# Parallel local attention and state-space mixer with modulated normalisation and gated merge

A Trainium2 kernel in raw Bass, and a series of changes to it. Each change is traced through the code, then its result is given.

The kernel normalises and modulates the tokens in 16 blocks of 128, projects them to eight kinds of features kept in DRAM scratch, prepares scan decays, runs an attention and a state-space mixer side by side, and merges both through gated projections. The large projections split each float32 operand into a high and a low part and sum three matmuls in PSUM. In `mixers`, 64 units run through mostly double-buffered slots, with each engine working up to two units ahead by means of `ahead`. In `merge`, 64 tiles in eight passes alternate between two slots. Inside a stage, cross-engine order comes from explicit semaphores: producers increment on completion and consumers wait for a count, mostly one derived from the unit or tile index.

## The inputs

The reference program's inputs, by name, type and shape:

~~~text
x: float32 [1, 2048, 1024]
c: float32 [1, 1024]
w_ada: float32 [1, 1024, 3072]
b_ada: float32 [1, 3072]
norm_w: float32 [1, 1024]
w_in: float32 [1, 1024, 9760]
q_norm_w: float32 [1, 64]
k_norm_w: float32 [1, 64]
rel_bias: float32 [32, 16]
sinks: float32 [1, 16]
conv_w: float32 [1, 4, 3072]
conv_b: float32 [1, 3072]
dt_bias: float32 [1, 32]
a_log: float32 [1, 32]
d_skip: float32 [1, 32]
ssm_norm_w: float32 [1, 2048]
w_attn_proj: float32 [1, 1024, 1024]
w_ssm_proj: float32 [1, 2048, 1024]
w_out: float32 [1, 1024, 1024]
~~~

## The kernel

This version passes the check below. Parts that the changes do not touch are left out, as marked.

~~~python
import math
from contextlib import ExitStack
import numpy as np
import concourse.bass as bass
from concourse import mybir
F32, F32R, U32 = mybir.dt.float32, mybir.dt.float32r, mybir.dt.uint32
ALU, ACT, AX = mybir.AluOpType, mybir.ActivationFunctionType, mybir.AxisListType.X
P = 128
D = 1024
S = 2048
KT = D // P
H, KV, HD = 16, 4, 64
GRP = H // KV
SW, SH, SG, SN = 2048, 32, 4, 128
R = SH // SG
CW = 4
NBLK = S // P
EPS = 1e-6
NEG = -1e30
BUCKETS, MAXDIST = 32, 128
MM = 512
C_Q = 0
C_K = C_Q + H * HD
C_V = C_K + KV * HD
C_ZA = C_V + KV * HD
C_ZM = C_ZA + H * HD
C_XBC = C_ZM + SW
XBC = SW + 2 * SG * SN
C_DT = C_XBC + XBC
C_G = C_DT + SH
KINDS = [("plain", C_DT, 1, "dt"), ("plain", C_V, 2, "v"), ("norm", C_K, 2, "k"), ("norm", C_Q, 8, "q"),
         ("silu", C_ZA, 8, "za"), ("silu", C_ZM, 16, "zm"), ("conv", C_XBC, 24, "xbc"), ("gate", C_G, 16, "g")]
NTILES = sum(k[2] for k in KINDS)
# ... lines 34 to 41 left out
def exists(n):
    return not isinstance(n, int) or n >= 0
def pairs(eng, count, body):
    for b in range(2):
        body(b, b, 0)
    with eng.Fori(1, count // 2) as i:
        for b in range(2):
            body(2 * i + b, b, i)
def dram_ap(t, offset, ap):
    return bass.AP(tensor=t.tensor, offset=offset, ap=ap)
def build(nc, a, out):
    scratch = {n: nc.dram_tensor("scr_" + n, (c * P, S), F32, kind="Internal").ap()
               for _, _, c, n in KINDS}
    scratch["attn"] = nc.dram_tensor("scr_attn", (D, S), F32, kind="Internal").ap()
    scratch["y"] = nc.dram_tensor("scr_y", (SW, S), F32, kind="Internal").ap()
    scratch["m"] = nc.dram_tensor("scr_m", (D, S), F32, kind="Internal").ap()
    scratch["rs"] = nc.dram_tensor("scr_rs", (SW // P, S), F32, kind="Internal").ap()
    scratch["rowcum"] = nc.dram_tensor("scr_rowcum", (NBLK * SH, P), F32, kind="Internal").ap()
    scratch["bias"] = nc.dram_tensor("scr_bias", (H, 2 * P), F32, kind="Internal").ap()
    with ExitStack() as ctx:
        def sb(n, s, d=F32):
            return ctx.enter_context(nc.sbuf_tensor(n, s, d))
# ... lines 64 to 74 left out
        with ExitStack() as hctx:
            h = [hctx.enter_context(nc.sbuf_tensor(n, [P, KT, S], F32R)) for n in ("h_hi", "h_lo")]
            normalise(nc, a, k, h)
            project(nc, a, scratch, k, h)
        with ExitStack() as dctx:
            dec = {n: dctx.enter_context(nc.sbuf_tensor("dec_" + n, [P, NBLK * SH], F32))
# ... lines 81 to 84 left out
class Stage:
# ... lines 86 to 91 left out
    def sb(self, n, s, d=F32):
        return self.ctx.enter_context(self.nc.sbuf_tensor(f"{self.name}_{n}", s, d))
    def ps(self, n, s):
        return self.ctx.enter_context(self.nc.psum_tensor(f"{self.name}_psum_{n}", s, F32))
    def sem(self, n):
        return self.ctx.enter_context(self.nc.semaphore(f"{self.name}_{n}"))
    def block(self):
        return self.ctx.enter_context(self.nc.Block())
def setup(nc, a, scratch, k):
    with Stage(nc, "setup") as st:
# ... lines 102 to 118 left out
        NSMALL, CONSTS = 11, 17
        @blk.sync
        def _(sp):
            sp.dma_start(ccol[:, :], a["c"]).then_inc(small, 16)
            for j in range(KT):
                if j >= 2:
                    sp.wait_ge(accd, j - 1)
                sp.dma_start(wada[:, j % 2, :], a["w_ada"][0, j * P:(j + 1) * P, :]).then_inc(wsem[j % 2], 16)
# ... lines 127 to 158 left out
        def _(pool):
            made = [0]
            def const(ins):
                made[0] += 1
                ins.then_inc(consts, 1)
                pool.wait_ge(consts, made[0])
            def select(t, keep, coefficients, fill):
                base, part, col = coefficients
                const(nc.gpsimd.affine_select(out=t[:, :], in_=t[:, :], compare_op=keep, fill=fill, base=base,
                                              pattern=[[col, P]], channel_multiplier=part))
            const(pool.memset(k["eps"][:, :], EPS))
            const(pool.memset(flip[:, :], 0.0))
            select(flip, ALU.not_equal, (1 - P, 1, 1), 1.0)
            const(pool.memset(k["ones"][:, :], 1.0))
            const(pool.memset(k["ident"][:, :], 0.0))
            select(k["ident"], ALU.not_equal, (0, 1, -1), 1.0)
            const(pool.memset(k["triu"][:, :], 1.0))
            select(k["triu"], ALU.is_ge, (0, -1, 1), 0.0)
            const(pool.memset(k["tril"][:, :], 1.0))
            select(k["tril"], ALU.is_gt, (0, 1, -1), 0.0)
            const(pool.memset(k["neg"][:, :], 0.0))
            select(k["neg"], ALU.is_ge, (0, 1, -1), NEG)
            const(pool.memset(k["negcur"][:, :], NEG))
            select(k["negcur"], ALU.is_ge, (0, 1, -1), 0.0)
            const(pool.memset(k["headones"][:, :], 0.0))
            for hh in range(P // HD):
                const(pool.memset(k["headones"][hh * HD:(hh + 1) * HD, hh * HD:(hh + 1) * HD], 1.0))
            assert made[0] == CONSTS
        @blk.tensor
        def _(pe):
            pe.wait_ge(onesem, 32)
            nc.tensor.matmul(pb[:, :], rel[:, :], onehot[:, :], start=True, stop=True).then_inc(brp, 1)
            pe.wait_ge(bld, 16)
            pe.wait_ge(consts, CONSTS)
            for g in range(H * P // MM):
                hs = slice(g * MM // P, (g + 1) * MM // P)
                last = nc.tensor.matmul(pf[:, hs, :], flip[:, :], skew[:, hs, :], start=True, stop=True)
            last.then_inc(flipped, 1)
            pe.wait_ge(accd, KT)
            for m in range(3 * KT):
                last = nc.tensor.matmul(pm[:, m:m + 1], acc[:, m * P:(m + 1) * P], k["ones"][:, 0:1], start=True, stop=True)
            last.then_inc(modp, 1)
# ... lines 201 to 224 left out
            nc.vector.tensor_tensor(mod[:, :], pm[:, 0:3 * KT], bada[:, :], ALU.add).then_inc(modd, 1)
            dve.wait_ge(modd, 1)
            nc.vector.tensor_copy(k["hshift"][:, :], mod[:, 0:KT])
            nc.vector.scalar_tensor_tensor(k["hscale"][:, :], mod[:, KT:2 * KT], 1.0, nw[:, :], ALU.add, ALU.mult)
            nc.vector.tensor_scalar(k["gate"][:, :], mod[:, 2 * KT:3 * KT], 0.5, None, ALU.mult).then_inc(fin, 1)
            dve.wait_ge(fin, 1)
def normalise(nc, a, k, h):
    h_hi, h_lo = h
    with Stage(nc, "norm") as st:
        x = st.sb("x", [P, 2, D]); xn = st.sb("xn", [P, 2, D]); h32 = st.sb("h32", [P, 2, D])
        ss = st.sb("ss", [P, 2]); root = st.sb("root", [P, 2]); rstd = st.sb("rstd", [P, 2])
        tp = st.ps("tp", [P, 2, D])
        x_loaded = [st.sem("x0_loaded"), st.sem("x1_loaded")]
# ... lines 238 to 241 left out
        def _(sp):
            def load(t, b, j):
                if exists(t - 2):
                    sp.wait_ge(x_normed, t - 1)
                sp.dma_start(x[:, b, :], a["x"][0, bass.ds(t * P, P), :]).then_inc(x_loaded[b], 16)
            pairs(sp, NBLK, load)
        @blk.scalar
        def _(act):
            def norm(t, b, j):
                act.wait_ge(x_loaded[b], 16 * j + 16)
                if exists(t - 2):
                    act.wait_ge(transposed, t - 1)
                nc.scalar.activation(xn[:, b, :], x[:, b, :], ACT.Square, accum_out=ss[:, b:b + 1]).then_inc(squares, 1)
                act.wait_ge(squares, t + 1)
                nc.scalar.activation(root[:, b:b + 1], ss[:, b:b + 1], ACT.Sqrt, bias=k["eps"][:, :], scale=1.0 / D).then_inc(rooted, 1)
                act.wait_ge(rstd_made, t + 1)
                nc.scalar.activation(xn[:, b, :], x[:, b, :], ACT.Copy, scale=rstd[:, b:b + 1]).then_inc(x_normed, 1)
                act.wait_ge(h_made, t + 1)
                nc.scalar.activation(h_hi[:, :, bass.ds(t * P, P)],
                                     h32[:, b, :].rearrange("p (k t) -> p k t", k=KT), ACT.Copy).then_inc(hi_made, 1)
            pairs(act, NBLK, norm)
        @blk.tensor
        def _(pe):
            def turn(t, b, j):
                pe.wait_ge(x_normed, t + 1)
                if exists(t - 2):
                    pe.wait_ge(scaled, t - 1)
                for kk in range(KT):
                    last = nc.tensor.transpose(tp[:, b, kk * P:(kk + 1) * P], xn[:, b, kk * P:(kk + 1) * P], k["ident"][:, :])
                last.then_inc(transposed, 1)
            pairs(pe, NBLK, turn)
        @blk.vector
        def _(dve):
            def split(t, b, j):
                dve.wait_ge(rooted, t + 1)
                nc.vector.reciprocal(rstd[:, b:b + 1], root[:, b:b + 1]).then_inc(rstd_made, 1)
                dve.wait_ge(transposed, t + 1)
                hv = h32[:, b, :].rearrange("p (k t) -> p k t", k=KT)
                nc.vector.tensor_tensor(hv, tp[:, b, :].rearrange("p (k t) -> p k t", k=KT),
                                        k["hscale"][:, :, None].to_broadcast([P, KT, P]), ALU.mult).then_inc(scaled, 1)
                dve.wait_ge(scaled, t + 1)
                nc.vector.tensor_tensor(hv, hv, k["hshift"][:, :, None].to_broadcast([P, KT, P]), ALU.add).then_inc(h_made, 1)
                dve.wait_ge(hi_made, t + 1)
                nc.vector.tensor_tensor(h_lo[:, :, bass.ds(t * P, P)], hv, h_hi[:, :, bass.ds(t * P, P)],
                                        ALU.subtract).then_inc(lo_made, 1)
            pairs(dve, NBLK, split)
            dve.wait_ge(lo_made, NBLK)
def project(nc, a, scratch, k, h):
    h_hi, h_lo = h
    with Stage(nc, "proj") as st:
        raw = st.sb("raw", [P, 2, KT, P])
        w_hi = [st.sb(f"w_hi{b}", [P, KT, P], F32R) for b in range(2)]
# ... lines 294 to 301 left out
        blk = st.block()
        def tiles(eng, body):
            n0 = 0
            for kind, col, count, name in KINDS:
# ... lines 306 to 318 left out
        def _(sp):
            def load(n, b, j, kind, col, name, e):
                if exists(n - 2):
                    sp.wait_ge(lo_made, n - 1)
                sp.dma_start(raw[:, b, :, :], a["w_in_" + name][bass.ds(e, 1)].rearrange("o p k c -> (o p) k c")).then_inc(w_loaded[b], 16)
            tiles(sp, load)
        @blk.tensor
        def _(pe):
            def product(n, b, j, kind, col, name, e):
                pe.wait_ge(lo_made, n + 1)
                if exists(n - 2):
                    pe.wait_ge(u_made, n - 1)
                for kk in range(KT):
                    for step, (wv, hv) in enumerate(((w_hi[b], h_hi), (w_hi[b], h_lo), (w_lo[b], h_hi))):
                        for c in range(S // MM):
                            last = nc.tensor.matmul(acc[:, b, c * MM:(c + 1) * MM], wv[:, kk, :], hv[:, kk, c * MM:(c + 1) * MM],
                                                    start=(kk == 0 and step == 0), stop=(kk == KT - 1 and step == 2))
                last.then_inc(multiplied, 1)
                if kind == "norm":
                    pe.wait_ge(squared, e + (before[name] + 1))
                    for c in range(S // MM):
                        last = nc.tensor.matmul(acc[:, b, c * MM:(c + 1) * MM], k["headones"][:, :], u[:, c * MM:(c + 1) * MM],
                                                start=True, stop=True)
                    last.then_inc(summed, 1)
            tiles(pe, product)
        @blk.scalar
        def _(act):
            def high(b, j):
                act.wait_ge(w_loaded[b], 16 * j + 16)
                nc.scalar.activation(w_hi[b][:, :, :], raw[:, b, :, :], ACT.Copy).then_inc(hi_made, 1)
            def finish(n, b, j, kind, col, name, e):
                if not (isinstance(n, int) and n == NTILES - 1):
# ... lines 351 to 380 left out
        def _(dve):
            def low(n, b):
                dve.wait_ge(hi_made, n + 1)
                if exists(n - 2):
                    dve.wait_ge(multiplied, n - 1)
                nc.vector.tensor_tensor(w_lo[b][:, :, :], raw[:, b, :, :], w_hi[b][:, :, :], ALU.subtract).then_inc(lo_made, 1)
# ... lines 387 to 410 left out
            BEGUN = {x[3]: sum(y[2] for y in order[:i]) for i, x in enumerate(order)}
# ... lines 412 to 416 left out
def decays(nc, scratch, k, dec):
    NCH = NBLK * SH
    TERMS = 8
# ... lines 420 to 427 left out
        def _(sp):
            sp.dma_start(dtt[:, :], scratch["dt"][0:SH, :]).then_inc(loaded, 16)
            sp.wait_ge(done, 1)
            sp.dma_start(scratch["rowcum"].rearrange("(m p) l -> p m l", p=P), rows[:, :, :]).then_inc(stored, 16)
            sp.wait_ge(stored, 16)
        @blk.tensor
        def _(pe):
            pe.wait_ge(biased, 1)
            for c in range(NBLK):
                last = nc.tensor.transpose(pt[:, c * SH:(c + 1) * SH], dtt[:, c * P:(c + 1) * P], k["ident"][0:SH, 0:SH])
            last.then_inc(turned, 1)
            pe.wait_ge(cumulated, 1)
            nc.tensor.matmul(pc[:, :], k["triu"][:, :], dta[:, :], start=True, stop=True)
            nc.tensor.matmul(pe_[:, :], k["ones"][:, :], dta[:, :], start=True, stop=True)
            for m in range(4):
                last = nc.tensor.matmul(pr[:, m, :], dta[:, m * P:(m + 1) * P], k["triu"][:, :], start=True, stop=True)
            last.then_inc(turned, 1)
        @blk.scalar
        def _(act):
            act.wait_ge(v1, 2)
            nc.scalar.activation(u[:, :], u[:, :], ACT.Exp, scale=-1.0).then_inc(a1, 1)
            act.wait_ge(turned, 2)
            nc.scalar.activation(dec["chunk"][:, :], pe_[:, :], ACT.Exp).then_inc(a1, 1)
            act.wait_ge(v1, 3 + 4 + TERMS + 3)
            nc.scalar.activation(dec["toend"][:, :], w[:, :], ACT.Exp).then_inc(a1, 1)
            act.wait_ge(a1, 3)
# ... lines 454 to 486 left out
def mixers(nc, scratch, k, dec):
    assert KV == SG
    G = SG
    XT = R * HD // P
    PAIRS = GRP // 2
    UNITS = 2 * G
    TURNS = NBLK // 2
    with Stage(nc, "mix") as st:
# ... lines 495 to 519 left out
        A_LOADS, S_LOADS = 4 * 16, 3 * 16
# ... lines 521 to 534 left out
        def ahead(i, m, by):
            return i + (m + by) // UNITS, (m + by) % UNITS
        def steps(eng, step):
            for m in range(UNITS):
                step(0, m, UNITS)
            with eng.Fori(1, TURNS - 1) as i:
                for m in range(UNITS):
                    step(i, m, UNITS)
            for m in range(UNITS):
                step(TURNS - 1, m, UNITS - 1 - m)
        def heads(t):
            return t.rearrange("q (half pair) k -> q half pair k", half=2)
        def loads(b, i, m):
            return i * (UNITS // 2) + (m // 2 + 1)
        @blk.sync
        def _(sp):
# ... lines 551 to 566 left out
            def load_gate(i, m):
                g, b, s = m % G, m % 2, m // G
                sp.dma_start(za[:, b, :, :], scratch["za"][g * GRP * HD:(g + 1) * GRP * HD, bass.ds((i * 2 + s) * P, P)]
                             .rearrange("(c p) t -> p c t", p=P)).then_inc(za_loaded[b], 16)
            def step(i, m, left):
                n, g, b, s = i * UNITS + m, m % G, m % 2, m // G
                t = bass.ds((i * 2 + s) * P, P)
                if left >= 2:
                    sp.wait_ge(v_turned, n + 1)
                    sp.wait_ge(seg_exp, n + 1)
                    sp.wait_ge(c_scaled, n + 1)
                    load_first(*ahead(i, m, 2))
                sp.wait_ge(ready, 1)
                sp.wait_ge(gated, n + 1)
                sp.dma_start(scratch["attn"][g * GRP * HD:(g + 1) * GRP * HD, t].rearrange("(c p) t -> p c t", p=P), o[:, b, :, :]).then_inc(o_stored[b], 16)
                if left >= 2:
                    load_gate(*ahead(i, m, 2))
                sp.wait_ge(z_gated, n + 1)
                sp.dma_start(scratch["y"][g * R * HD:(g + 1) * R * HD, t].rearrange("(c p) t -> p c t", p=P), y[:, b, :, :]).then_inc(y_stored[b], 16)
                if left >= 2:
                    load_scan_gate(*ahead(i, m, 2))
# ... lines 588 to 599 left out
            for b in range(2):
                sp.wait_ge(o_stored[b], 16 * NBLK * G // 2)
                sp.wait_ge(y_stored[b], 16 * NBLK * G // 2)
        @blk.tensor
        def _(pe):
            def scores(i, m):
                n, g, b, s = i * UNITS + m, m % G, m % 2, m // G
                pe.wait_ge(a_loaded[b], A_LOADS * loads(b, i, m))
                if exists(n - 1):
                    if exists(n - 1 - G):
# ... lines 610 to 621 left out
            def prepare(i, m):
                n, b = i * UNITS + m, m % 2
                pe.wait_ge(s_loaded[b], S_LOADS * loads(b, i, m))
                if exists(n - 1):
                    pe.wait_ge(masked, n)
                nc.tensor.matmul(p_cb[:, 0, :], bt[:, b, :], ct[:, b, :], start=True, stop=True).then_inc(cb_made, 1)
                if exists(n - 1):
                    pe.wait_ge(xdt_made, n)
                pe.wait_ge(x_loaded[b], 16 * loads(b, i, m))
                for c in range(XT):
                    last = nc.tensor.transpose(p_xt[:, c, :], xt[:, m % 4, c, :], k["ident"][:, :])
                last.then_inc(x_turned, 1)
                if exists(n - 2):
                    pe.wait_ge(state_new, n + (G - 1))
                elif exists(n - 1):
                    pe.wait_ge(b_copied, n)
                    pe.wait_ge(v_made, n)
                nc.tensor.transpose(b_psum, bt[:, b, :], k["ident"][:, :]).then_inc(b_turned, 1)
                nc.tensor.transpose(v_psum, vt[:, b, :], k["ident"][0:HD, 0:HD]).then_inc(v_turned, 1)
            def turn_p(i, m):
                n, b = i * UNITS + m, m % 2
                pe.wait_ge(normalised, n + 1)
                if exists(n - 1):
                    pe.wait_ge(p_copied, n)
                for h in range(GRP):
                    last = nc.tensor.transpose(p_pt[:, h, :], sc[:, b, h, :], k["ident"][:, :])
                last.then_inc(p_turned, 1)
            def outputs(i, m, more):
                n, g, b = i * UNITS + m, m % G, m % 2
                pe.wait_ge(xdt_made, n + 1)
# ... lines 652 to 654 left out
                if exists(n - 1):
                    pe.wait_ge(skipped, n)
                for r in range(R):
                    to = p_y[HD * (r % 2):HD * (r % 2) + HD, r // 2, :]
                    nc.tensor.matmul(to, xdt[:, b, r, :], seg[:, b, r, :], start=True, stop=False)
                    last = nc.tensor.matmul(to, state[g][:, r, :], cx[:, b, r, :], start=False, stop=True)
                last.then_inc(y_made, 1)
                pe.wait_ge(b_copied, n + (2 if more else 1))
                pe.wait_ge(v_made, n + (2 if more else 1))
                pe.wait_ge(xend_made, n + 1)
                nc.tensor.matmul(p_st[:, :, :], btok[:, b, :], xend[:, b, :, :], start=True, stop=True).then_inc(states_made, 1)
            def weigh(i, m):
                n, g, s = i * UNITS + m, m % G, m // G
# ... lines 668 to 674 left out
                    to = p_av[HD * half:HD * half + HD, 0:PAIRS, :]
                    hs = slice(PAIRS * half, PAIRS * half + PAIRS)
                    last = nc.tensor.matmul(to, vals[g][s][:, :], pcur[:, hs, :], start=True, stop=not both)
                    if both:
                        last = nc.tensor.matmul(to, vals[g][1 - s][:, :], pprev[:, hs, :], start=False, stop=True)
                last.then_inc(weighed, 1)
            def norm(i, m, after):
                n = i * UNITS + m
                pe.wait_ge(y_added, n + 1)
                pe.wait_ge(masked, n + 1 + after)
                nc.tensor.matmul(p_sums[:, m // G, m % G, bass.ds(i, 1)], ysum[:, :], k["ones"][:, 0:1], start=True, stop=True).then_inc(y_summed, 1)
            def step(i, m, left):
                turn_p(i, m)
                outputs(i, m, left)
                weigh(i, m)
                if exists(i * UNITS + m - 1):
                    norm(*ahead(i, m, -1), 2 if left else 1)
                if left >= 2:
                    scores(*ahead(i, m, 2))
                    prepare(*ahead(i, m, 2))
# ... lines 695 to 700 left out
            pe.wait_ge(rstd_made, 1)
            nc.tensor.transpose(p_cb[0:NBLK * G, 0, :], rs[:, :], k["ident"][:, :]).then_inc(rs_turned, 1)
        @blk.scalar
        def _(act):
            def copies(i, m):
                n, g, b, s = i * UNITS + m, m % G, m % 2, m // G
                act.wait_ge(v_turned, n + 1)
                nc.scalar.activation(vals[g][s][:, :], v_psum, ACT.Copy).then_inc(v_made, 1)
                act.wait_ge(b_turned, n + 1)
                nc.scalar.activation(btok[:, b, :], b_psum, ACT.Copy).then_inc(b_copied, 1)
            def exponentials(i, m):
                n, g, b, s = i * UNITS + m, m % G, m % 2, m // G
                act.wait_ge(s_loaded[b], S_LOADS * loads(b, i, m))
                if exists(n - 2):
                    act.wait_ge(y_made, n - 1)
# ... lines 716 to 734 left out
            def square(i, m):
                n, b = i * UNITS + m, m % 2
                act.wait_ge(z_gated, n + 1)
                if exists(n - 1):
                    act.wait_ge(y_added, n)
                nc.scalar.activation(ysq[:, :, :], y[:, b, :, :], ACT.Square).then_inc(squared, 1)
            def step(i, m, left):
                n, b = i * UNITS + m, m % 2
                act.wait_ge(p_turned, n + 1)
                if exists(n - 1):
                    act.wait_ge(cur_made, n)
                nc.scalar.activation(probs[:, :, :], p_pt[:, :, :], ACT.Copy).then_inc(p_copied, 1)
                if exists(n - 1):
                    square(*ahead(i, m, -1))
                if left:
                    exponentials(*ahead(i, m, 1))
                    probabilities(*ahead(i, m, 1))
                if left >= 2:
                    copies(*ahead(i, m, 2))
# ... lines 754 to 758 left out
            square(TURNS - 1, UNITS - 1)
            act.wait_ge(y_summed, NBLK * G)
            act.wait_ge(masked, NBLK * G)
            nc.scalar.activation(logs[:, :], p_cb[:, 2, 0:NBLK * G], ACT.Ln, bias=k["eps"][:, :], scale=1.0 / (R * HD)).then_inc(logged, 1)
            act.wait_ge(logged, 1)
            nc.scalar.activation(rs[:, :], logs[:, :], ACT.Exp, scale=-0.5).then_inc(rstd_made, 1)
            act.wait_ge(rs_turned, 1)
            nc.scalar.activation(rs_rows[:, :], p_cb[0:NBLK * G, 0, :], ACT.Copy).then_inc(rs_copied, 1)
        @blk.gpsimd
        def _(pool):
# ... lines 769 to 790 left out
            def sum_squares(i, m):
                n = i * UNITS + m
                pool.wait_ge(squared, n + 1)
                nc.gpsimd.tensor_tensor(ysq[:, 0:XT // 2, :], ysq[:, 0:XT // 2, :], ysq[:, XT // 2:XT, :], ALU.add).then_inc(halved, 1)
                pool.wait_ge(halved, n + 1)
                if exists(n - 1):
                    pool.wait_ge(y_summed, n)
                nc.gpsimd.tensor_tensor(ysum[:, :], ysq[:, 0, :], ysq[:, 1, :], ALU.add).then_inc(y_added, 1)
            def decay(i, m):
                n, g, s = i * UNITS + m, m % G, m // G
                pool.wait_ge(ready, 1)
                pool.wait_ge(y_made, n + 1)
                nc.gpsimd.tensor_tensor(state[g][:, :, :], state[g][:, :, :],
                                        dec["chunk"][:, bass.ds((i * 2 + s) * SH + g * R, R)][:, :, None].to_broadcast([P, R, HD]),
                                        ALU.mult).then_inc(decayed, 1)
            def step(i, m, left):
                masks(i, m)
                if exists(i * UNITS + m - 1):
                    sum_squares(*ahead(i, m, -1))
                if left:
                    end_inputs(*ahead(i, m, 1))
                decay(i, m)
            end_inputs(0, 0)
            steps(pool, step)
            sum_squares(TURNS - 1, UNITS - 1)
            pool.wait_ge(y_added, NBLK * G)
        @blk.vector
        def _(dve):
            def scan_inputs(i, m):
                n, g, b, s = i * UNITS + m, m % G, m % 2, m // G
                dve.wait_ge(cb_made, n + 1)
                nc.vector.tensor_tensor(cbm[:, b, :], p_cb[:, 0, :], k["triu"][:, :], ALU.mult).then_inc(masked, 1)
                dve.wait_ge(x_turned, n + 1)
                if exists(n - 2):
                    dve.wait_ge(xend_made, n - 1)
                    dve.wait_ge(y_made, n - 1)
                nc.vector.tensor_tensor(xdt[:, b, :, :], p_xt[:, :, :].rearrange("p c (h d) -> p (c h) d", d=HD),
                                        dec["dt"][:, bass.ds((i * 2 + s) * SH + g * R, R)][:, :, None].to_broadcast([P, R, HD]), ALU.mult).then_inc(xdt_made, 1)
            def maxima(i, m):
                n, g, b, s = i * UNITS + m, m % G, m % 2, m // G
# ... lines 831 to 849 left out
                nc.vector.tensor_scalar(nmx[:, b, :], mx[:, b, :], -1.0, None, ALU.mult).then_inc(negated, 1)
                nc.vector.tensor_tensor(esv, sink, mxv, ALU.subtract).then_inc(sink_shifted, 1)
            def denominators(i, m):
                n, b = i * UNITS + m, m % 2
                dve.wait_ge(exp_made, n + 1)
                dve.wait_ge(sink_exp, n + 1)
                nc.vector.tensor_tensor(den[:, b, :], den[:, b, :], es[:, b, :], ALU.add).then_inc(denominated, 1)
                dve.wait_ge(denominated, n + 1)
                nc.vector.reciprocal(rden[:, b, :], den[:, b, :]).then_inc(inverted, 1)
            def scaled(i, m):
                n, b = i * UNITS + m, m % 2
                dve.wait_ge(row_exp, n + 1)
                nc.vector.tensor_tensor(cx[:, b, :, :], cx[:, b, :, :], ct[:, b, None, :].to_broadcast([P, R, P]), ALU.mult).then_inc(c_scaled, 1)
                dve.wait_ge(seg_exp, n + 1)
                dve.wait_ge(masked, n + 1)
                nc.vector.tensor_tensor(seg[:, b, :, :], seg[:, b, :, :], cbm[:, b, None, :].to_broadcast([P, R, P]), ALU.mult).then_inc(m_made, 1)
            def skip(i, m):
                n, g, b = i * UNITS + m, m % G, m % 2
                dve.wait_ge(y_made, n + 1)
                dve.wait_ge(x_loaded[b], 16 * loads(b, i, m))
                if exists(n - 2):
                    dve.wait_ge(squared, n - 1)
                    dve.wait_ge(y_stored[b], 16 * (i * (UNITS // 2) + m // 2))
                for c in range(XT):
                    last = nc.vector.scalar_tensor_tensor(y[:, b, c, :], xt[:, m % 4, c, :], k["dskip"][:, g * XT + c:g * XT + c + 1], p_y[:, c, :],
                                                          ALU.mult, ALU.add)
                last.then_inc(skipped, 1)
            def new_state(i, m):
                n, g = i * UNITS + m, m % G
                dve.wait_ge(states_made, n + 1)
                dve.wait_ge(decayed, n + 1)
                nc.vector.tensor_tensor(state[g][:, :, :], state[g][:, :, :], p_st[:, :, :], ALU.add).then_inc(state_new, 1)
            def gate(i, m):
                n, b = i * UNITS + m, m % 2
                dve.wait_ge(weighed, n + 1)
                dve.wait_ge(za_loaded[b], 16 * loads(b, i, m))
                if exists(n - 2):
                    dve.wait_ge(o_stored[b], 16 * (i * (UNITS // 2) + m // 2))
                nc.vector.tensor_tensor(o[:, b, :, :], p_av[:, 0:PAIRS, :], za[:, b, :, :], ALU.mult).then_inc(gated, 1)
            def gate_scan(i, m):
                n, b = i * UNITS + m, m % 2
                dve.wait_ge(skipped, n + 1)
                dve.wait_ge(zm_loaded[b], 16 * loads(b, i, m))
                nc.vector.tensor_tensor(y[:, b, :, :], y[:, b, :, :], zt[:, b, :, :], ALU.mult).then_inc(z_gated, 1)
            def step(i, m, left):
                if left:
                    scan_inputs(*ahead(i, m, 1))
                    maxima(*ahead(i, m, 1))
                skip(i, m)
                new_state(i, m)
                gate(i, m)
                if left:
                    denominators(*ahead(i, m, 1))
                    scaled(*ahead(i, m, 1))
                gate_scan(i, m)
            for g in range(G):
                nc.vector.memset(state[g][:, :, :], 0.0).then_inc(state_new, 1)
            nc.vector.tensor_tensor(bias_cur[:, :, :], k["bias"][:, :, :], k["neg"][:, None, :].to_broadcast([P, H, P]), ALU.add).then_inc(ready, 1)
            nc.vector.tensor_tensor(bias_prev[:, :, :], k["bias"][:, :, :], k["negcur"][:, None, :].to_broadcast([P, H, P]), ALU.add).then_inc(ready, 1)
            dve.wait_ge(state_new, G)
            dve.wait_ge(ready, 2)
            scan_inputs(0, 0)
            maxima(0, 0)
            denominators(0, 0)
            scaled(0, 0)
            steps(dve, step)
            dve.wait_ge(state_new, G + NBLK * G)
def merge(nc, a, scratch, k, out):
    HALF = S // 2
    PASSES = [(half, what) for half in range(2) for what in ("attn", "y0", "y1")] + [(0, "out"), (1, "out")]
    NJ = D // P
    TT = HALF // P
    LAST = NJ * len(PASSES) - 1
    PART = {"y0": 0, "y1": KT}
    normed_before = [KT * sum(w in PART for _, w in PASSES[:p]) for p in range(len(PASSES) + 1)]
    with Stage(nc, "merge") as st:
# ... lines 926 to 943 left out
        blk = st.block()
        weight = {"attn": a["w_attn_proj"], "y0": a["w_ssm_proj_0"], "y1": a["w_ssm_proj_1"], "out": a["w_out"]}
        source = {"attn": scratch["attn"], "y0": scratch["y"][0:D, :], "y1": scratch["y"][D:2 * D, :], "out": scratch["m"]}
        OUT0 = NJ * sum(w != "out" for _, w in PASSES)
        def tiles(eng, body):
            for p in range(len(PASSES)):
                lo, hi = (1 if p == 0 else 0), NJ // 2 - (1 if p == len(PASSES) - 1 else 0)
                n0 = NJ * p
                if lo:
                    for b in range(2):
                        body(b, b, 0, p, b)
                with eng.Fori(lo, hi) as i:
                    for b in range(2):
                        body(2 * i + (n0 + b), b, i + n0 // 2, p, 2 * i + b)
                if hi < NJ // 2:
                    for b in range(2):
                        body(LAST - 1 + b, b, LAST // 2, p, NJ - 2 + b)
        @blk.sync
        def _(sp):
            def chunk(c, b, h, p, j):
                half, what = PASSES[p]
                if exists(c - 2):
                    sp.wait_ge(a_lo_made, c - 1)
                sp.dma_start(a_raw[:, b, :], source[what][bass.ds(j * P, P), half * HALF:(half + 1) * HALF]).then_inc(a_loaded[b], 16)
                if what in PART:
                    rs = scratch["rs"][PART[what]:PART[what] + KT, half * HALF:(half + 1) * HALF][bass.ds(j, 1), :]
                    sp.dma_start(rs_row[:, b, :], rs.to_broadcast([P, HALF])).then_inc(rs_loaded[b], 16)
            def load(n, b, h, p, j):
                half, what = PASSES[p]
                cols = slice(half * HALF, (half + 1) * HALF)
                row = j * P if isinstance(j, int) else sp.snap(j * P)
                if exists(n - 2):
                    sp.wait_ge(w_lo_made, n - 1)
                sp.dma_start(raw[:, b, :, :], weight[what][bass.ds(j, 1)].rearrange("o p k c -> (o p) k c")).then_inc(w_loaded[b], 16)
                if p + 1 < len(PASSES):
                    if PASSES[p + 1][1] == "out":
                        for bb in range(2):
                            sp.wait_ge(stored[bb], 16 * (NJ // 2) * (3 * (PASSES[p + 1][0] + 1)))
                    chunk(n + KT, b, h + KT // 2, p + 1, j)
                if what in ("y0", "y1"):
                    sp.wait_ge(stored[b], 16 * (h - 3))
                if what == "out":
                    sp.wait_ge(a_lo_made, KT)
                if exists(n - 2):
                    sp.wait_ge(res_made, n - 1)
                if what == "out":
                    sp.dma_start(side[:, b, :].rearrange("p (t c) -> p t c", c=P),
                                 a["x"][0, cols, bass.ds(row, P)].rearrange("(t p) c -> p t c", p=P)).then_inc(side_loaded[b], 16)
                else:
                    g0 = 0 if what == "attn" else D
                    sp.dma_start(side[:, b, :], scratch["g"][g0:g0 + D][bass.ds(row, P), cols]).then_inc(side_loaded[b], 16)
                if what in ("y0", "y1"):
                    sp.dma_start(prev[:, b, :], scratch["m"][bass.ds(row, P), cols]).then_inc(prev_loaded[b], 16)
            for b in range(2):
                chunk(b, b, 0, 0, b)
            with sp.Fori(1, KT // 2) as i:
                for b in range(2):
                    chunk(2 * i + b, b, i, 0, 2 * i + b)
            tiles(sp, load)
        @blk.gpsimd
        def _(pool):
            def store(n, b, h, p, j):
                half, what = PASSES[p]
                pool.wait_ge(res_made, n + 1)
                if what == "out":
                    pool.dma_start(out[0, half * HALF:(half + 1) * HALF, bass.ds(j * P, P)].rearrange("(t p) c -> p t c", p=P),
                                   res[:, b, :].rearrange("p (t c) -> p t c", c=P)).then_inc(stored[b], 16)
                else:
                    pool.dma_start(scratch["m"][bass.ds(j * P, P), half * HALF:(half + 1) * HALF], res[:, b, :]).then_inc(stored[b], 16)
            tiles(pool, store)
            for b in range(2):
                pool.wait_ge(stored[b], 16 * (LAST + 1) // 2)
        @blk.tensor
        def _(pe):
            def product(n, b, h, p, j):
                half, what = PASSES[p]
                s = p % 2
                pe.wait_ge(w_lo_made, n + 1)
                pe.wait_ge(a_lo_made, KT * (p + 1))
                if exists(n - 2):
                    pe.wait_ge(res_made, n - 1)
                for kk in range(KT):
                    for step, (wv, av) in enumerate(((w_hi[b], a_hi[s]), (w_hi[b], a_lo[s]), (w_lo[b], a_hi[s]))):
                        for c in range(HALF // MM):
                            last = nc.tensor.matmul(acc[:, b, c * MM:(c + 1) * MM], wv[:, kk, :], av[:, kk, c * MM:(c + 1) * MM],
                                                    start=(kk == 0 and step == 0), stop=(kk == KT - 1 and step == 2))
                last.then_inc(multiplied, 1)
                if what == "out":
                    pe.wait_ge(out_gated, n - (OUT0 - 1))
                    for t in range(TT):
                        last = nc.tensor.transpose(tok[:, b, t, :], prev[:, b, t * P:(t + 1) * P], k["ident"][:, :])
                    last.then_inc(turned, 1)
            tiles(pe, product)
        @blk.scalar
        def _(act):
            def high_w(b, h):
                act.wait_ge(w_loaded[b], 16 * h + 16)
                nc.scalar.activation(w_hi[b][:, :, :], raw[:, b, :, :], ACT.Copy).then_inc(w_hi_made, 1)
            def high_a(c, b, h, p, j):
                if PASSES[p][1] in PART:
                    act.wait_ge(a_normed, c - (KT * p - normed_before[p] - 1))
                else:
                    act.wait_ge(a_loaded[b], 16 * h + 16)
                nc.scalar.activation(a_hi[p % 2][:, bass.ds(j, 1), :], a_raw[:, b, None, :], ACT.Copy).then_inc(a_hi_made, 1)
            def step(n, b, h, p, j):
                if not (isinstance(n, int) and n == LAST):
                    if exists(n - 1):
                        act.wait_ge(multiplied, n)
                    high_w(1 - b, h + b)
                if p + 1 < len(PASSES):
                    high_a(n + KT, b, h + KT // 2, p + 1, j)
                if PASSES[p][1] == "out":
                    act.wait_ge(multiplied, n + 1)
                    nc.scalar.activation(prev[:, b, :], acc[:, b, :], ACT.Copy, scale=k["gate"][:, bass.ds(j, 1)]).then_inc(out_gated, 1)
            for b in range(2):
                high_a(b, b, 0, 0, b)
            with act.Fori(1, KT // 2) as i:
                for b in range(2):
                    high_a(2 * i + b, b, i, 0, 2 * i + b)
            high_w(0, 0)
            tiles(act, step)
        @blk.vector
        def _(dve):
            def low_w(n, b):
                dve.wait_ge(w_hi_made, n + 1)
                if exists(n - 2):
                    dve.wait_ge(multiplied, n - 1)
                nc.vector.tensor_tensor(w_lo[b][:, :, :], raw[:, b, :, :], w_hi[b][:, :, :], ALU.subtract).then_inc(w_lo_made, 1)
            def low_a(c, b, h, p, j):
                dve.wait_ge(a_hi_made, c + 1)
                nc.vector.tensor_tensor(a_lo[p % 2][:, bass.ds(j, 1), :], a_raw[:, b, None, :], a_hi[p % 2][:, bass.ds(j, 1), :], ALU.subtract).then_inc(a_lo_made, 1)
            def norm_a(c, b, h, p, j):
                if PASSES[p][1] not in PART:
# ... lines 1077 to 1080 left out
                nc.vector.scalar_tensor_tensor(a_raw[:, b, :], a_raw[:, b, :], k["ssmw"][:, part:part + KT][:, bass.ds(j, 1)], rs_row[:, b, :],
                                               ALU.mult, ALU.mult).then_inc(a_normed, 1)
            def step(n, b, h, p, j):
                what = PASSES[p][1]
                if not (isinstance(n, int) and n == LAST):
                    low_w(n + 1, 1 - b)
                if p + 1 < len(PASSES):
                    norm_a(n + KT, b, h + KT // 2, p + 1, j)
                    low_a(n + KT, b, h + KT // 2, p + 1, j)
                dve.wait_ge(side_loaded[b], 16 * h + 16)
                if exists(n - 2):
                    dve.wait_ge(stored[b], 16 * h)
                if what == "out":
                    dve.wait_ge(turned, n - (OUT0 - 1))
                    nc.vector.tensor_tensor(res[:, b, :], tok[:, b, :, :].rearrange("p t c -> p (t c)"), side[:, b, :], ALU.add).then_inc(res_made, 1)
                    return
                dve.wait_ge(multiplied, n + 1)
                if what == "attn":
                    nc.vector.tensor_tensor(res[:, b, :], acc[:, b, :], side[:, b, :], ALU.mult).then_inc(res_made, 1)
                    return
                nc.vector.tensor_tensor(res[:, b, :], acc[:, b, :], side[:, b, :], ALU.mult).then_inc(gated, 1)
                seen = NJ * (1 + PASSES[p][0])
                dve.wait_ge(gated, n - (seen - 1))
                dve.wait_ge(prev_loaded[b], 16 * (h - (seen // 2 - 1)))
                nc.vector.tensor_tensor(res[:, b, :], res[:, b, :], prev[:, b, :], ALU.add).then_inc(res_made, 1)
# ... lines 1106 to 1133 left out
def kernel(**inputs):
# ... lines 1135 to 1138 left out
    for name, v in layouts({n: np.asarray(v) for n, v in inputs.items()}).items():
        arrays["in_" + name] = v
        aps[name] = nc.dram_tensor("in_" + name, v.shape, mybir.dt.from_np(v.dtype), kind="ExternalInput").ap()
    out = nc.dram_tensor("out", (1, S, D), F32, kind="ExternalOutput").ap()
# ... lines 1143 to 1146 left out
~~~

## The check

Each version is built for the chip and then run in the instruction-level simulator with its race detector on. The run must end, and the outputs must be finite and agree with the reference within bounds. A version can fail by a data race (a PSUM bank conflict among them), a semaphore race, a deadlock, NaN or inf, wrong values, a read of memory that it has not written, or a refusal by the build. The simulator fills memory that was never written with NaN and refuses most reads of bytes that still belong to an earlier tile.

## Change 1, to the kernel above

~~~diff
--- before.py
+++ after.py
@@ -947,11 +947,11 @@
         OUT0 = NJ * sum(w != "out" for _, w in PASSES)
         def tiles(eng, body):
             for p in range(len(PASSES)):
-                lo, hi = (1 if p == 0 else 0), NJ // 2 - (1 if p == len(PASSES) - 1 else 0)
                 n0 = NJ * p
+                lo, hi = (1 if n0 in (0, OUT0) else 0), NJ // 2 - (1 if p == len(PASSES) - 1 else 0)
                 if lo:
                     for b in range(2):
-                        body(b, b, 0, p, b)
+                        body(n0 + b, b, n0 // 2, p, b)
                 with eng.Fori(lo, hi) as i:
                     for b in range(2):
                         body(2 * i + (n0 + b), b, i + n0 // 2, p, 2 * i + b)
@@ -968,13 +968,15 @@
                 if what in PART:
                     rs = scratch["rs"][PART[what]:PART[what] + KT, half * HALF:(half + 1) * HALF][bass.ds(j, 1), :]
                     sp.dma_start(rs_row[:, b, :], rs.to_broadcast([P, HALF])).then_inc(rs_loaded[b], 16)
+            def load_w(b, p, j):
+                sp.dma_start(raw[:, b, :, :], weight[PASSES[p][1]][bass.ds(j, 1)].rearrange("o p k c -> (o p) k c")).then_inc(w_loaded[b], 16)
             def load(n, b, h, p, j):
                 half, what = PASSES[p]
                 cols = slice(half * HALF, (half + 1) * HALF)
                 row = j * P if isinstance(j, int) else sp.snap(j * P)
                 if exists(n - 2):
                     sp.wait_ge(w_lo_made, n - 1)
-                sp.dma_start(raw[:, b, :, :], weight[what][bass.ds(j, 1)].rearrange("o p k c -> (o p) k c")).then_inc(w_loaded[b], 16)
+                    load_w(b, p, j)
                 if p + 1 < len(PASSES):
                     if PASSES[p + 1][1] == "out":
                         for bb in range(2):
@@ -995,6 +997,7 @@
                 if what in ("y0", "y1"):
                     sp.dma_start(prev[:, b, :], scratch["m"][bass.ds(row, P), cols]).then_inc(prev_loaded[b], 16)
             for b in range(2):
+                load_w(b, 0, b)
                 chunk(b, b, 0, 0, b)
             with sp.Fori(1, KT // 2) as i:
                 for b in range(2):
~~~

In merge, the sync engine now issues the first two weight loads through load_w, each ahead of the chunk load of the same slot, and tiles also peels the first two tiles of the pass that starts at OUT0. Two things are to be checked: whether raw[:, b] is loaded exactly once per tile, in step with w_loaded[b], and whether the peeled tiles carry the right n, h and j on every engine.

`load` calls `load_w` under `if exists(n - 2)`, so tiles 0 and 1, whose n is a plain integer, skip it. The loop that issues the first two chunk loads also calls `load_w(b, 0, b)` for exactly those two tiles, and `load_w` reads only an input weight. Every later tile waits for `w_lo_made` to reach n - 1 and loads once. That count means `low_w` of tile n - 2 is done, and `low_w` had waited for ScalarE's copy, so both readers of `raw[:, b]` have finished. With n = 2h + b, the load of tile n is number h + 1 on `w_loaded[b]`, which is what `16 * h + 16` in `high_w` asks for.

`OUT0` is 8 * 6 = 48, so `lo` is 1 for p = 0 and p = 6. At p = 6 the peeled call is `body(48 + b, b, 24, 6, b)`; trip i = 0 of the loop gave the same n, h and j. The loop then covers tiles 50 to 55. With integer n, `exists(46)` and `exists(47)` are true, `LAST` is 63, and `n - (OUT0 - 1)` gives 1 and 2. Each engine keeps its sequence.

Verdict: it passes the check.

Result: the version passed the check.

## Change 2, to the kernel above

~~~diff
--- before.py
+++ after.py
@@ -678,10 +678,11 @@
                     if both:
                         last = nc.tensor.matmul(to, vals[g][1 - s][:, :], pprev[:, hs, :], start=False, stop=True)
                 last.then_inc(weighed, 1)
-            def norm(i, m, after):
+            def norm(i, m, more):
                 n = i * UNITS + m
                 pe.wait_ge(y_added, n + 1)
-                pe.wait_ge(masked, n + 1 + after)
+                if more:
+                    pe.wait_ge(masked, n + 2)
                 nc.tensor.matmul(p_sums[:, m // G, m % G, bass.ds(i, 1)], ysum[:, :], k["ones"][:, 0:1], start=True, stop=True).then_inc(y_summed, 1)
             def step(i, m, left):
                 turn_p(i, m)
~~~

In mixers, the third parameter of norm becomes a condition, more, under which TensorE waits for masked to reach n + 2 before the matmul into p_sums. Two things are to be checked: whether scan_inputs is clear of p_cb wherever that matmul could collide with its read, and whether the values that norm's callers pass give the right wait on masked at every unit.

TensorE's `prepare` writes `p_cb[:, 0, :]`; VectorE's `scan_inputs` reads it and raises `masked`. ScalarE later takes the sums from `p_cb[:, 2, 0:NBLK * G]`, so the matmul into `p_sums` writes the same tensor, 1,024 bytes further along each partition and in the same 2 KiB bank. The Trainium skill's page "PSUM — Partial Sum Buffer" forbids two engines in one bank and quadrant at once, reads included. TensorE's step 0 ends with `prepare` of unit 2. Its step 1 calls `norm` for unit 0, now waiting for `masked` at 2, which units 0 and 1 supply. The read for unit 2 opens VectorE's step 1, after `gate_scan` of unit 0. The wait on `y_added` reaches back through `squared` and `z_gated` only to that `gate_scan`. The matmul can therefore write while `scan_inputs` of unit 2 reads.

The printed caller passes `2 if left else 1`. Both values are true, so at that call the wait is always n + 2, although the read of unit n + 2 needs n + 3 while `left` is nonzero. The two engines race on the bank.

Verdict: it fails with a data race.

Result: the version failed with a data race.

~~~text
PsumBankConflict: PSUM bank conflict (core 0): PE WRITE(mix_psum_cb) and the earlier DVE READ(mix_psum_cb) both use PSUM bank 5, partitions 0-31, and nothing orders them: the earlier instruction is DVE instruction #379 and engine PE is only synchronized with DVE instructions through #378. Two engines may not access one 2048-byte PSUM bank within the same 32-partition quadrant at the same time, reads included and whether or not their bytes overlap (here partitions 0-127 on DVE and 0-127 on PE): the bank is one single-ported RAM per partition and the hardware does not arbitrate. On trn2 the NEFF runs to completion and NRT reports TRAINIUM_NC_ERROR_TYPE_PSUM_COLLISION (NRT_EXEC_COMPLETED_WITH_ERR, code 1004), a colliding read can return corrupted data and a colliding Activation or DVE write is mostly dropped; measured for every pairing of a PE write, an Activation read or write and a DVE read or write in one block, clean across quadrants and across banks. Order the two with a semaphore wait, or put them on different banks. (neuron-cc's scheduler fences such pairs, in a pass concourse does not run; Tile serializes the accesses to each PSUM bank.)
[cut]
~~~

## Change 3, to the kernel above

~~~diff
--- before.py
+++ after.py
@@ -1015,25 +1015,32 @@
                 pool.wait_ge(stored[b], 16 * (LAST + 1) // 2)
         @blk.tensor
         def _(pe):
+            def turn(n, b):
+                pe.wait_ge(out_gated, n - OUT0)
+                for t in range(TT):
+                    last = nc.tensor.transpose(tok[:, b, t, :], prev[:, b, t * P:(t + 1) * P], k["ident"][:, :])
+                last.then_inc(turned, 1)
             def product(n, b, h, p, j):
                 half, what = PASSES[p]
                 s = p % 2
                 pe.wait_ge(w_lo_made, n + 1)
-                pe.wait_ge(a_lo_made, KT * (p + 1))
+                first = isinstance(n, int) and n == 0
+                if not first:
+                    pe.wait_ge(a_lo_made, KT * (p + 1))
                 if exists(n - 2):
                     pe.wait_ge(res_made, n - 1)
                 for kk in range(KT):
+                    if first:
+                        pe.wait_ge(a_lo_made, kk + 1)
+                    if kk == KT // 2 and what == "out" and not (isinstance(n, int) and n == OUT0):
+                        turn(n, 1 - b)
                     for step, (wv, av) in enumerate(((w_hi[b], a_hi[s]), (w_hi[b], a_lo[s]), (w_lo[b], a_hi[s]))):
                         for c in range(HALF // MM):
                             last = nc.tensor.matmul(acc[:, b, c * MM:(c + 1) * MM], wv[:, kk, :], av[:, kk, c * MM:(c + 1) * MM],
                                                     start=(kk == 0 and step == 0), stop=(kk == KT - 1 and step == 2))
                 last.then_inc(multiplied, 1)
-                if what == "out":
-                    pe.wait_ge(out_gated, n - (OUT0 - 1))
-                    for t in range(TT):
-                        last = nc.tensor.transpose(tok[:, b, t, :], prev[:, b, t * P:(t + 1) * P], k["ident"][:, :])
-                    last.then_inc(turned, 1)
             tiles(pe, product)
+            turn(LAST + 1, LAST % 2)
         @blk.scalar
         def _(act):
             def high_w(b, h):
~~~

In merge, TensorE's product waits on a_lo_made per kk for the first tile, and the output transposes move into turn, issued midway through the next tile's product. Two things are to be checked: whether turned receives exactly one increment per output tile, after out_gated covers that tile's prev slot, and whether each a_lo_made threshold covers the a_hi and a_lo slices read after it.

In `tiles`, `lo` is 1 only for p = 0, so pass 6, with n0 = 48, runs wholly inside `Fori`, and there n is `2 * i + (n0 + b)`, not a Python integer. The test `isinstance(n, int) and n == OUT0` is therefore false for tile 48, and its `product` issues `turn(n, 1 - b)`. That call waits for `out_gated` at 48 - 48 = 0, which is met at once. It transposes `prev[:, 1]`, left from the y1 pass, into `tok[:, 1]` and raises `turned` to 1.

For tile 48 VectorE waits for `turned` at 48 - 47 = 1 and then reads `tok[:, 0]`. The stray increment satisfies that wait. The transposes that fill `tok[:, 0]` belong to tile 49's `product`, after `out_gated` reaches 1, and nothing else holds VectorE back for them. `turned` receives 17 increments for 16 tiles, and the first read finds a slot that merge has never written.

For tile 0 the waits at `kk + 1` hold: `low_a` of chunk kk waited for `a_hi_made` at kk + 1, so both slices exist. The read of `tok` breaks the version.

Verdict: it reads memory that it has not written, or goes out of bounds.

Result: the version read memory that it had not written, or went out of bounds.

~~~text
RuntimeError: Attempt to read data for psum tensor merge_psum_tok (id: 18) accessed memory that's potentially conflicting with
  - proj_psum_acc (line 95, 
~~~
